# A change to a kernel

A Trainium2 kernel in Tile. Each change is traced through the code before it is run; then its result is given, and at the end why.

## The inputs

From the reference program:

~~~python
D_MODEL = 1024
BATCH = 1
SEQ = 2048
DEPTH = 1
CHUNK = 64
MEM_LEN = 256
FOX_HEADS = 8
FOX_HEAD_DIM = 64
FOX_WIDTH = FOX_HEADS * FOX_HEAD_DIM
POOL_WIDTH = D_MODEL - FOX_WIDTH
POOL_WINDOWS = (2, 4, 8, 16)
POOL_GROUPS = len(POOL_WINDOWS)
POOL_GROUP_DIM = POOL_WIDTH // POOL_GROUPS
IN_COLS = 3 * FOX_WIDTH + POOL_WIDTH + FOX_HEADS
MEM_HEADS = 4
MEM_HEAD_DIM = 128
MEM_WIDTH = MEM_HEADS * MEM_HEAD_DIM
D_FF = ((-(-8 * D_MODEL // 3) + 255) // 256) * 256
Q_BLOCK = 128
EPS = 1e-6
kernel_name = "fox_pool_hybrid_encoder"
_drawn_inputs = setup_inputs
def setup_inputs(seed: int = 0) -> dict:
    key = jax.random.key(seed)
    ks = jax.random.split(key, 24)
    f32 = jnp.float32
    D = D_MODEL
    def nrm(k, shape, fan_in):
        return jax.random.normal(k, shape, f32) * (fan_in ** -0.5)
    def gain(k, shape):
        return 1.0 + 0.05 * jax.random.normal(k, shape, f32)
    return {
        "x": jax.random.normal(ks[0], (BATCH, SEQ, D), f32),
        "mem": jax.random.normal(ks[1], (BATCH, MEM_LEN, D), f32),
        "g_mix": gain(ks[2], (DEPTH, D)),
        "w_in": nrm(ks[3], (DEPTH, D, IN_COLS), D),
        "b_forget": 3.0 + 0.5 * jax.random.normal(ks[4], (DEPTH, FOX_HEADS), f32),
        "g_q_fox": gain(ks[5], (DEPTH, FOX_HEAD_DIM)),
        "g_k_fox": gain(ks[6], (DEPTH, FOX_HEAD_DIM)),
        "w_pool": nrm(ks[7], (DEPTH, POOL_GROUPS, POOL_GROUP_DIM, POOL_GROUP_DIM), POOL_GROUP_DIM),
        "pool_scale": gain(ks[8], (DEPTH, POOL_WIDTH)),
        "w_out": nrm(ks[9], (DEPTH, D, D), D),
        "g_mem_q": gain(ks[10], (DEPTH, D)),
        "g_mem_kv": gain(ks[11], (DEPTH, D)),
        "w_mem_q": nrm(ks[12], (DEPTH, D, MEM_WIDTH), D),
        "w_mem_kv": nrm(ks[13], (DEPTH, D, 2 * MEM_WIDTH), D),
        "g_q_mem": gain(ks[14], (DEPTH, MEM_HEAD_DIM)),
        "g_k_mem": gain(ks[15], (DEPTH, MEM_HEAD_DIM)),
        "w_mem_out": nrm(ks[16], (DEPTH, MEM_WIDTH, D), MEM_WIDTH),
        "g_ffn": gain(ks[17], (DEPTH, D)),
        "w_gate_up": nrm(ks[18], (DEPTH, D, 2 * D_FF), D),
        "w_down": nrm(ks[19], (DEPTH, D_FF, D), D_FF),
    }
def setup_inputs(seed=0):
    import zlib
    import numpy as np
    out = dict(_drawn_inputs(seed))
    spreads = {}
    factors = {'g_q_fox': 6.075,
     'g_k_fox': 5.966,
     'g_mem_q': 8.0,
     'g_mem_kv': 8.0,
     'g_q_mem': 8.0,
     'g_k_mem': 8.0,
     'g_ffn': 8.0}
    for name, (base, spread) in spreads.items():
        noise = np.random.default_rng([zlib.crc32(name.encode()), seed]).standard_normal(out[name].shape)
        drawn = base * np.exp(spread * noise) if base else spread * noise
        out[name] = __import__('jax').numpy.asarray(drawn.astype(out[name].dtype))
    for name, factor in factors.items():
        out[name] = (out[name] * factor).astype(out[name].dtype)
    return out
~~~

## The kernel

This version passes the check below. Parts that the changes do not touch are left out, as marked.

~~~python
from contextlib import ExitStack
import concourse.bass as bass
import concourse.tile as tile
from concourse import mybir
from concourse.masks import make_identity
from concourse._compat import with_exitstack
F32 = mybir.dt.float32
F32R = mybir.dt.float32r
AF = mybir.ActivationFunctionType
ALU = mybir.AluOpType
AX = mybir.AxisListType
PSUM = bass.MemoryType.PSUM
DRAM = bass.MemoryType.DRAM
P = 128
S = 2048
D = 1024
KD = D // P
# ... lines 18 to 21 left out
POOLW = D - FOXW
NG = 4
MEM = 256
MH = 4
MW = MH * P
# ... lines 27 to 34 left out
def block_kernel(ctx: ExitStack, tc: tile.TileContext, x, xT, memT, cols, rows, w_qkvf, w_p, w_pool, w_out,
                 w_mem_q, w_mem_kv, w_mem_out, w_gu, w_down, g_ffn_row, out):
# ... lines 37 to 39 left out
    act, dve, pool, pe, sp = nc.scalar, nc.vector, nc.gpsimd, nc.tensor, nc.sync
    def opened(stack, name, bufs=1, **kw):
        return stack.enter_context(tc.tile_pool(name=name, bufs=bufs, reuse_waits="tile", **kw))
    def f(ap):
        return ap.bitcast(F32)
# ... lines 45 to 49 left out
    def sub_hi(lo, src, hi, eng=None):
        (eng or dve).tensor_tensor(out=lo, in0=src, in1=f(hi), op=ALU.subtract)
    def mm3(ps, st, mv, first, last, goes_on=False):
        (sh, sl), (mh, ml) = st, mv
# ... lines 54 to 58 left out
            pool.tensor_scalar(out=ms, in0=ms, scalar1=inv_n, scalar2=EPS, op0=ALU.mult, op1=ALU.add)
        else:
            pool.tensor_scalar(out=ms, in0=ms, scalar1=EPS, scalar2=None, op0=ALU.add)
        n = ms.shape[-1]
        pool.tensor_tensor(out=outp, in0=ms, in1=mhalf[:, :n], op=ALU.pow)
    cst = opened(ctx, "cst")
    dr = opened(ctx, "dr", space=DRAM)
    colt = cst.tile([P, 32], F32, name="colt")
    sp.dma_start(colt[:], cols)
    rowt = cst.tile([P, 200], F32, name="rowt")
    g_mix, g_mem_q, g_mem_kv = (colt[:, 8 * i:8 * i + 8] for i in range(3))
    pscale, gq_mem, gk_mem = colt[:, 24:28], colt[:, 28:29], colt[:, 29:30]
    gqf, gkf, bfor = rowt[:, 0:64], rowt[:, 64:128], rowt[:, 128:136]
    pinv = rowt[:, 136:200].rearrange("p (g t) -> p g t", g=NG)
    ident = cst.tile([P, P], F32, name="ident")
    make_identity(nc, ident[:])
    ones = cst.tile([P, P], F32, name="ones")
    pool.memset(ones[:], 1.0)
    gffn = cst.tile([P, KD], F32, name="gffn")
    mhalf = cst.tile([P, 16], F32, name="mhalf")
    pool.memset(mhalf[:], -0.5)
    gqs = rowt[:, :128].rearrange("p (a d) -> p a d", a=2)
    identr = cst.tile([P, P], F32R, name="identr")
    gqm = cst.tile([P, 1], F32, name="gqm")
    def more_constants():
        dve.tensor_copy(identr[:], ident[:])
        dve.tensor_scalar(out=gqf, in0=gqf, scalar1=-(DH ** -0.5), scalar2=None, op0=ALU.mult)
        dve.tensor_scalar(out=gqm[:], in0=gq_mem, scalar1=P ** -0.5, scalar2=None, op0=ALU.mult)
    rstd = cst.tile([P, NT], F32, name="rstd")
    qkT = [dr.tile([4, P, S], F32, name=f"qkT{n}") for n in range(2 * H // 4)]
    vd = dr.tile([H, P, NT, P], F32, name="vd")
    cd = dr.tile([P, P], F32, name="cd")
    ld = [dr.tile([P, 4], F32, name=f"ld{n}") for n in range(4 * H)]
    mkvd = dr.tile([4, P, 1024], F32, name="mkvd")
# ... lines 93 to 100 stand in the diff
    hpa = opened(hps, "hpa")
    def slab(n, pl=None, dt=F32):
        n = ("qs", "kh", "kl", "cb")[n]
        return (pl or hpa).tile([P, S], dt, tag=n, name=n, bufs=1)
    xstack, lstack = ExitStack(), ExitStack()
    zp = opened(lstack, "zp")
    fl = zp.tile([P, H, NT], F32, name="fl")
    xp = opened(xstack, "xp", side="right")
    class Slots:
        def __init__(self, pl, shape, name, n):
            self.pl, self.shape, self.name = pl, shape, name
            self.free = list(range(n))
        def take(self, dt):
            n = self.free.pop(0)
            return n, self.pl.tile(self.shape, dt, tag=f"{self.name}{n}", name=f"{self.name}{n}", bufs=1)
    xsl = Slots(xp, [P, 2, B], "xl", 9)
    xlow = []
    def x_load(b, src=xTk, qs=range(4)):
        while len(xlow) > 4:
            xsl.free.append(xlow.pop(0))
        tiles = []
        for q in qs:
            n, raw = xsl.take(F32)
            sp.dma_start(raw[:], src[:, 2 * q:2 * q + 2, b * B:(b + 1) * B])
            tiles.append((n, raw))
        return tiles
    def x_split(tiles, part=None, qs=range(4), join=True):
        for q in qs:
            n, raw = tiles[q]
            hi = xp.tile([P, 2, B], F32R, tag="xhi", name="xhi", bufs=8)
            act.copy(hi[:], raw[:])
            if part is not None:
                sq = xp.tile([P, 2, B], F32, tag="xsq", name="xsq", bufs=2)[:] if q else part
                act.activation(sq, raw[:], AF.Square, scale=1.0 / 32.0)
# ... lines 135 to 140 left out
            xsl.free.append(n)
            xlow.append(m)
            tiles[q] = hi, lo
    def x_part(tiles, k):
        return tuple(t_[:, k % 2] for t_ in tiles[k // 2])
    def x_parts(tiles):
        return tuple(zip(*(x_part(tiles, k) for k in range(KD))))
    def split_gain(hi, lo, raw, gain):
        act.activation(hi, raw, AF.Copy, scale=gain)
        dve.scalar_tensor_tensor(out=lo, in0=raw, scalar=gain, in1=f(hi), op0=ALU.mult, op1=ALU.subtract)
    def split(hi, lo, raw, gain=None, eng=None):
        if gain is None:
            act.copy(hi, raw)
            sub_hi(lo, raw, hi, eng)
        else:
            split_gain(hi, lo, raw, gain)
    whi = [None] * KD
    wlo = [None] * KD
    wph = [None] * KD
    wpl = [None] * KD
    HIS = 16
    with ExitStack() as c0:
# ... lines 163 to 172 left out
        def token_rstd(ssp, outp):
            ms = xp.tile([P, 2], F32, tag="ms", name="ms", bufs=2)
# ... lines 175 to 180 left out
        kv = [[kvp.tile([P, MW], F32, name=f"kv{m}{a}") for a in range(2)] for m in range(2)]
        wk = [None] * KD
        wsl = Slots(wa, [P, WP], "wl", KD)
        w_raw = [None] * KD
        def w_in_hi(k, dt):
            return wa.tile([P, WP], dt, tag=f"wh{k}", name=f"wh{k}", bufs=1)
        def load_kv(k):
            wk[k] = w_in_hi(k, F32)[:, :2 * MW]
            sp.dma_start(wk[k], w_mem_kv[k * P:(k + 1) * P, :])
        def split_kv(k):
            t_ = slab(k % 3, dt=F32R)
            hi, lo = t_[:, :2 * MW], t_[:, 2 * MW:]
            w_ = MW if k == 0 else 2 * MW
            for c in range(0, 2 * MW, w_):
                split(hi[:, c:c + w_], lo[:, c:c + w_], wk[k][:, c:c + w_], g_mem_kv[:, k:k + 1])
            return hi, lo
        def load_w_in(k):
            n, raw = wsl.take(F32) if k < KD - 1 else (None, slab(3))
            w_raw[k] = n, raw[:, :QKVF]
            sp.dma_start(w_raw[k][1], w_qkvf[k * P:(k + 1) * P, :])
        def split_w_in(k):
# ... lines 202 to 204 left out
            split(whi[k], wlo[k], raw, g_mix[:, k:k + 1])
            wsl.free.append(n)
# ... lines 207 to 216 left out
        mpart = xp.tile([P, 2, B], F32, tag="part", name="part", bufs=1)
        mr = cst.tile([P, 2], F32, name="mr")
        for k in range(KD):
# ... lines 220 to 222 left out
            elif k < 4:
# ... lines 224 to 230 left out
            for m in range(2):
                ms_ = slice(m * P, (m + 1) * P)
                for a in range(2):
                    as_ = slice(a * MW, (a + 1) * MW)
                    mm3(kv[m][a][:], (mh[:, ms_], ml[:, ms_]), (wh[:, as_], wl[:, as_]), k == 0, k == KD - 1)
            if k < 4:
                load_kv(k + 4)
            if k == 1:
                sp.dma_start(rowt[:], rows.partition_broadcast(P))
                load_w_in(0)
            if k == 3:
                for c in range(1, KD):
# ... lines 243 to 247 left out
            if k == 5:
                part = xp.tile([P, 2, B], F32, tag="part", name="part", bufs=1)
                x_split(xt, part[:])
        split_w_in(1)
        sp.dma_start(gffn[:], g_ffn_row.rearrange("(k p) -> p k", p=P))
        mks_ = [slab(n, dt=F32R)[:].rearrange("p (a c) -> p a c", a=2) for n in (2, 0)]
        mkv = [t_[:, a] for t_ in mks_ for a in range(2)]
        mkh, mkl = (t_.rearrange("p (h m) -> p h m", h=MH) for t_ in mkv[:2])
        mvh, mvl = (t_.rearrange("p (m c) -> p m c", m=2) for t_ in mkv[2:])
        mks, msk = ([zp.tile([P, MH, P], F32, tag="st", name="mks", bufs=4) for _ in range(2)] for _ in range(2))
# ... lines 258 to 260 left out
        for n in range(2, 4):
            sp.dma_start(mkvd[n], f(mkv[n]))
        kvs.close()
        def mem_key_norms():
            for m in range(2):
                act.activation(msk[m][:], mks[m][:], AF.Square)
                ms = zp.tile([P, MH], F32, tag="mkms", name="mkms", bufs=2)
                dve.tensor_reduce(out=ms[:], in_=msk[m][:], axis=AX.X, op=ALU.add)
                rk = zp.tile([P, MH], F32, tag="mkr", name="mkr", bufs=2)
# ... lines 270 to 272 left out
        def mem_keys():
# ... lines 274 to 279 left out
            for n in range(2):
                sp.dma_start(mkvd[n], f(mkv[n]))
        with ExitStack() as c1:
            zpp = opened(xstack, "zpp", space=PSUM)
            def project(i, j, hs, ls, ns, k_outer=False):
                zps = {n: zpp.tile([P, ZC[n + 1] - ZC[n]], F32, tag="z", name="zps", bufs=4) for n in ns}
                ts = slice(j * P, (j + 1) * P)
                for k, n in ([(k, n) for k in range(KD) for n in ns] if k_outer else [(k, n) for n in ns for k in range(KD)]):
                    sl = slice(ZC[n], ZC[n + 1])
                    mm3(zps[n][:], (hs[k][:, ts], ls[k][:, ts]), (whi[k][:, sl], wlo[k][:, sl]), k == 0, k == KD - 1)
# ... lines 290 to 296 left out
            for k in range(2, KD):
# ... lines 298 to 301 left out
            def normed_heads(i, z):
# ... lines 303 to 307 left out
                sp.dma_start(vd[:, :, i, :].rearrange("h p c -> p h c"), vq[:, :1024].rearrange("p (h c) -> p h c", h=H))
# ... lines 309 to 312 left out
                ms = zp.tile([P, 2 * H], F32, tag="zms", name="zms", bufs=2)
                dve.tensor_reduce(out=ms[:], in_=qf, axis=AX.X, op=ALU.add)
                rq = zp.tile([P, 2 * H], F32, tag="zrq", name="zrq", bufs=2)
# ... lines 316 to 330 left out
            def split_heads(*st):
                gained_heads(*st)
                return head_parts(*st)
            def to_heads(i, zr, qs):
                for q in qs:
                    st = zp.tile([P, 4, P], F32, tag="st", name="st", bufs=4)
# ... lines 337 to 340 left out
                    act.copy(st[:], tp[:])
                    sp.dma_start(qkT[q][:, :, i * P:(i + 1) * P].rearrange("h p t -> p h t"), st[:])
            wp = opened(lstack, "wp")
            def project_p(hs, ls, zs, ks, gs=range(NG)):
                per = NG // len(zs)
                for k, g in ([(k, g) for k in ks for g in gs] if per == 1 else
                             [(k, g) for g in gs for k in ks]):
                    mm3(zs[g // per][:, g % per], (wph[k][:, g * P:(g + 1) * P], wpl[k][:, g * P:(g + 1) * P]),
                        (hs[k], ls[k]), k == 0, k == KD - 1)
            def put_w_p(pl, k):
                wph[k] = pl.tile([P, POOLW], F32R, name=f"wph{k}")
                wpl[k] = pl.tile([P, POOLW], F32R, name=f"wpl{k}")
            def load_w_p(k):
                if k < NPRE:
                    raw = zp.tile([P, 4, P], F32, tag="st", name="wpr", bufs=4)
                else:
                    raw = xp.tile([P, 2, B], F32, tag="xsq" if k == NPRE else "part", name="wpr",
                                  bufs=2 if k == NPRE else 1)
                w_raw[k] = raw[:].rearrange("p a c -> p (a c)")
                sp.dma_start(w_raw[k], w_p[k * P:(k + 1) * P, :])
            def split_w_p(k):
                split(wph[k][:], wpl[k][:], w_raw[k], g_mix[:, k:k + 1])
            def stat_diag(b):
                diag = xp.tile([P, 2, B], F32, tag="xsq", name="diag", bufs=2)[:, 0].rearrange("p (j t) -> p j t", j=2)
# ... lines 365 to 372 left out
            def stat_rows(rbp):
                rb = xp.tile([P, 2, B], F32, tag="xsq", name="rbs", bufs=2)[:, 0]
                act.copy(rb, rbp[:])
                return rb
            def columns(b, zs, rb, prev):
                pT = pt.tile([P, NG, HIS + B], F32, tag="pT", name="pT", bufs=2)
# ... lines 379 to 382 left out
                per = NG // len(zs)
                for i, z in enumerate(zs):
# ... lines 385 to 387 left out
            def cumulated():
                HN = H * NT
                cp = lambda n: pt.tile([P, HN], F32, name=n)
                utri, e, mn = cp("utri"), cp("fe"), cp("fmin")
                pool.affine_select(out=utri[:], in_=ones[:], pattern=[[1, P]], compare_op=ALU.is_ge, fill=0.0, base=0,
                                   channel_multiplier=-1)
                flv = fl[:].rearrange("p h i -> p (h i)")
                dve.tensor_scalar(out=mn[:], in0=flv, scalar1=0.0, scalar2=None, op0=ALU.min)
                dve.scalar_tensor_tensor(out=e[:], in0=mn[:], scalar=2.0, in1=flv, op0=ALU.mult, op1=ALU.subtract)
                act.activation(e[:], e[:], AF.Exp)
                act.activation(e[:], e[:], AF.Ln, bias=ones[:, 0:1], scale=1.0)
                dve.tensor_tensor(out=e[:], in0=mn[:], in1=e[:], op=ALU.subtract)
                yield
                tots = pt.tile([P, H, NT], F32, name="tots")
                car = pt.tile([P, H, NT], F32, name="car")
                tot = tpp.tile([P, HN], F32, tag="ss", name="tot", bufs=1)
                pe.matmul(tot[:], lhsT=ones[:], rhs=e[:], start=True, stop=True)
                dve.tensor_copy(tots[:].rearrange("p h i -> p (h i)"), tot[:])
                pool.memset(car[:], 0.0)
                for i in range(1, NT):
                    dve.tensor_tensor(out=car[:, :, i:i + 1], in0=car[:, :, i - 1:i], in1=tots[:, :, i - 1:i], op=ALU.add)
                yield
                loc = tpp.tile([P, HN], F32, tag="ss", name="loc", bufs=1)
                pe.matmul(loc[:], lhsT=utri[:], rhs=e[:], start=True, stop=True)
                dve.tensor_tensor(out=e[:], in0=loc[:], in1=car[:].rearrange("p h i -> p (h i)"), op=ALU.add)
                yield
                ctp = tpp.tile([P, P], F32, tag="ss", name="ctp", bufs=1)
                pe.transpose(ctp[:], e[:], ident[:])
                dve.tensor_copy(mn[:], ctp[:])
                sp.dma_start(cd[:], mn[:])
                yield
            NPRE = 6
            NB = S // B
            zr, st_ = None, None
            for b in range(NB):
                hs, ls = x_parts(xt)
                for j in range(2):
                    i = 2 * b + j
# ... lines 426 to 431 stand in the diff
                        for k in range(NPRE, KD):
                            load_w_p(k)
                    if i == 0:
                        zps = zps0
                    else:
                        zps = project(i, j, hs, ls, range(1))
                        if i > 1:
                            to_heads(i - 2, zr, (3,))
                        else:
                            mem_keys()
                        if j == 0:
                            ssp = token_sums(part)
                        zps.update(project(i, j, hs, ls, range(1, 4)))
                        zr = split_heads(*st_)
# ... lines 446 to 455 stand in the diff
                        to_heads(i - 1, zr, range(3))
                    st_ = normed_heads(i, z)
                    if j == 0:
                        if b + 1 < NB:
                            part = xp.tile([P, 2, B], F32, tag="part", name="part", bufs=1)
                            x_split(xt, part[:])
                        else:
# ... lines 463 to 468 stand in the diff
            project_p(*nxt, zs, range(NPRE))
            was.close()
            wp2 = opened(xstack, "wp2", side="right")
            wq_ = opened(xstack, "wo_pool", side="right")
            pt = opened(xstack, "pt", side="right")
            xt = x_load(1)
            for k in range(NPRE, KD):
                put_w_p(wp2, k)
                split_w_p(k)
            cum = cumulated()
            next(cum)
            gained_heads(*st_)
            raw_pool = zp.tile([P, NG, P], F32, tag="st", name="wr", bufs=4)
            sp.dma_start(raw_pool[:], w_pool.rearrange("g c d -> c g d"))
            x_split(xt, qs=range(2))
            wop_raw = []
            for g in range(NG):
                wop_raw.append(pt.tile([P, D], F32, tag="xr", name="wr", bufs=4))
                sp.dma_start(wop_raw[g][:], w_out[FOXW + g * P:FOXW + (g + 1) * P, :])
            project_p(*nxt, zs, range(NPRE, KD))
            pT = columns(0, zs, rb, None)
            x_split(xt, qs=range(2, 4))
            zr = head_parts(*st_)
            first.__exit__(None, None, None)
    cdr = cd[:].rearrange("(h i) t -> h (i t)", h=H)
    def load_values(h):
        v = hp.tile([P, NT, P], F32R, tag="v", name="v", bufs=2)
        sp.dma_start(f(v[:]), vd[h])
        return v
    def load_head(h, pl, queue=sp):
        qs, kh, kl = (slab(n, pl, F32R) for n in range(3))
        cb = slab(3, pl)
        queue.dma_start(f(qs[:]), qkT[h // 4][h % 4])
        for a in range(2):
# ... lines 503 to 506 left out
    with xstack:
        def split_part(pl, raw, name):
            hi = pl.tile([P, 512], F32R, name=name + "h")
            lo = pl.tile([P, 512], F32R, name=name + "l")
            split(hi[:], lo[:], raw)
            return hi, lo
        wpT = [wp2.tile([P, NG, P], F32R, name=f"wpT{c}") for c in "hl"]
        def turn_w_pool():
            tp = tpp.tile([P, NG, P], F32, tag="tp", name="tp", bufs=3)
            for g in range(NG):
                pe.transpose(tp[:, g], raw_pool[:, g], ident[:])
            for g in range(NG):
                split_gain(wpT[0][:, g], wpT[1][:, g], tp[:, g], pscale[:, g:g + 1])
        def fold_w_pool():
            for a in range(2):
                for g in range(NG):
# ... lines 523 to 525 left out
                    split(hi[:], lo[:], ps[:])
        def windows(b, pT):
            cur = pT
            mixed = pt.tile([P, NG, B], F32, tag="mixed", name="mixed")
            for st in range(NG):
                sh = 1 << st
                lead = 2 * sh - 1
                nx = pt.tile([P, NG, HIS + B], F32, tag=f"s{st % 2}", name=f"s{st}")
                dve.tensor_tensor(out=nx[:, st:, lead:], in0=cur[:, st:, lead:],
                                   in1=cur[:, st:, lead - sh:HIS + B - sh], op=ALU.add)
                dve.scalar_tensor_tensor(out=mixed[:, st], in0=nx[:, st, HIS:], scalar=1.0 / (2 * sh),
                                         in1=pT[:, st, HIS:], op0=ALU.mult, op1=ALU.subtract)
                if b == 0:
                    dve.tensor_tensor(out=mixed[:, st, :HIS], in0=nx[:, st, HIS:2 * HIS], in1=pinv[:, st],
                                      op=ALU.mult)
                    dve.tensor_tensor(out=mixed[:, st, :HIS], in0=mixed[:, st, :HIS], in1=pT[:, st, HIS:2 * HIS],
# ... lines 542 to 544 left out
        def mixed_parts(mixed):
            mxh = pt.tile([P, NG, B], F32R, tag="mxh", name="mxh", bufs=2)
            mxl = pt.tile([P, NG, B], F32R, tag="mxl", name="mxl", bufs=2)
# ... lines 548 to 550 left out
        def out_pool(b, mxh, mxl):
            for j in range(2):
                i = 2 * b + j
                ts = slice(j * P, (j + 1) * P)
                if b < NB - 1:
                    xr = pt.tile([P, D], F32, tag="xr", name="xr", bufs=4)[:]
                    sp.dma_start(xr, x[i * P:(i + 1) * P, :])
                else:
                    xr = x_last[:, j]
                for a in range(2):
                    ps = tpp.tile([P, 512], F32, tag="tp", name="oo", bufs=3)
                    for g in range(NG):
                        mm3(ps[:], (mxh[:, g, ts], mxl[:, g, ts]), (wop[g, a][0][:], wop[g, a][1][:]),
                            g == 0, g == NG - 1)
                    as_ = slice(a * 512, (a + 1) * 512)
                    dve.tensor_tensor(out=xr[:, as_], in0=ps[:], in1=xr[:, as_], op=ALU.add)
                (pool if b < NB - 1 else sp).dma_start(h1d[i][:], xr)
        with in_order():
            mixed, mxs, wop = {}, {}, {}
            for n in range(NB + 2):
                if 0 < n < NB:
                    hs, ls = nxt
                    zs = [zpp.tile([P, 2, B], F32, tag="z", name="zp", bufs=4) for _ in range(2)]
                    project_p(hs, ls, zs, range(KD), range(2))
# ... lines 575 to 579 left out
                    project_p(hs, ls, zs, range(KD), range(2, 4))
                    if n + 1 < NB:
                        xt = x_load(n + 1)
                        x_split(xt)
                    pT = columns(n, zs, rb, pT)
                    if n + 1 < NB:
                        rb = stat_rows(rbp)
                    if n <= 3:
                        next(cum)
                if n + 1 < NB:
                    nxt = x_parts(xt)
                if n == 5:
                    head0 = load_head(0, hpa)
                if n == NB:
                    lstack.close()
                    hp = opened(hps, "hp")
                    x_last = hp.tile([P, 2, D], F32, tag="v", name="xr", bufs=2)
                    sp.dma_start(x_last[:], x[(NT - 2) * P:, :].rearrange("(j p) c -> p j c", p=P))
                    v0 = load_values(0)
                if n == 2:
                    fold_w_pool()
                if n - 2 >= 0:
                    out_pool(n - 2, *mxs.pop(n - 2))
                if 0 <= n - 1 < NB:
                    mxs[n - 1] = mixed_parts(mixed.pop(n - 1))
                if n == 0:
                    rb = stat_rows(stat_bcast(stat_diag(1)))
                if n + 2 < NB:
                    diag = stat_diag(n + 2)
                if n < NB:
                    mixed[n] = windows(n, pT)
                if n == 1:
                    for a in range(2):
                        for g in range(NG):
                            wop[g, a] = split_part(wq_, wop_raw[g][:, a * 512:(a + 1) * 512], f"wop{g}{a}")
    LEAD, LAG = 22, 3
# ... lines 616 to 622 stand in the diff
        c = (wdp.tile([P, NT, P], F32R, tag="wd", name="v", bufs=1) if i == 1 else
             hp.tile([P, NT, P], F32R, tag="v", name="v", bufs=2))
        cats[i] = c[:, :NG], c[:, NG:2 * NG], f(c[:, 2 * NG:3 * NG])
        sp.dma_start(cats[i][2], catT[i // 4][:, i % 4 * P:(i % 4 + 1) * P].rearrange("(k p) t -> p k t", p=P))
    def split_cat(i):
        hi, lo, raw = cats[i]
        dve.tensor_copy(hi, raw)
        sub_hi(lo, raw, hi)
    with ExitStack() as c0:
        spool = opened(c0, "spool")
        tpool = opened(c0, "tpool")
        sps = opened(c0, "sps", space=PSUM)
        tps = opened(c0, "tps", space=PSUM)
        aps = opened(c0, "aps", space=PSUM)
        due = []
        def later(n, fn):
            due.append([n, fn])
        def tick():
            for e_ in due:
                e_[0] -= 1
            for e_ in [e_ for e_ in due if e_[0] <= 0]:
                due.remove(e_)
                e_[1]()
        def row_tile(b, g, dt):
            n, w_ = f"s{b}g{g}", min(1024, 512 * (b + 1) - 1024 * g)
            t_ = spool.tile([P, 4 * w_ + 2], dt, tag=n, name=n, bufs=1)
            if dt == F32R:
                dve.memset(f(t_[:, 4 * w_:]), 0.0)
            return t_[:, :4 * w_].rearrange("p (q c) -> p q c", q=4)
        def score_items(unit):
            h, b = unit["u"]
            qs, kh, kl, cb, v = unit["head"]
            unit["l"] = l = tpool.tile([P, 4, 2], F32, tag="l", name="l", bufs=4)
            pool.memset(l[:], 0.0)
            unit["exps"] = [[], []]
            tiles = [row_tile(b, g, F32) for g in range(b // 2 + 1)]
            for q in range(4):
                i = 4 * b + q
                n = (i + 1) * P
                s = [t_[:, q] for t_ in tiles]
# ... lines 663 to 667 left out
                for c in range(b + 1):
# ... lines 669 to 672 left out
                    for a, kk in enumerate((kh, kl)):
# ... lines 674 to 677 left out
                    if c == b:
                        ng = mx[:, 4:5] if b else mx[:, 0:1]
                        if b:
                            later(3, lambda mx=mx, ng=ng: dve.tensor_reduce(out=ng, in_=mx[:, :b + 1], axis=AX.X,
                                                                             op=ALU.min))
                        def expo(s=s, l=l, q=q, ng=ng, n=n, g=0):
                            v_ = s[g][:, :min(1024, n - 1024 * g)]
                            unit["exps"][g].append(act.activation(v_, v_, AF.Exp, bias=ng, scale=-1.0,
                                                                  accum_out=l[:, q, g:g + 1]))
                        later(EX, expo)
                        if n > 1024:
                            later(EX + X2, lambda expo=expo: expo(g=1))
                    yield True
            later(EX + X2 + INV, lambda: inverse(unit))
        def inverse(unit):
# ... lines 693 to 696 left out
            def turned_over():
                dve.reciprocal(li[:], li[:])
                sp.dma_start(ld[4 * h + b], li[:])
                later(BACK - RECIP, lambda: inverse_back(unit))
            later(RECIP, turned_over)
        def inverse_back(unit):
            h, b = unit["u"]
            unit["lb"] = lbs = tpool.tile([P, 512], F32, tag="lbs", name="lbs", bufs=3)
            sp.dma_start(lbs[:], ld[4 * h + b].rearrange("t q -> (t q)").partition_broadcast(P))
        def finish(unit, acc):
# ... lines 707 to 713 left out
            later(SCALE, lambda: scale(unit, fo))
        def scale(unit, fo):
# ... lines 716 to 720 left out
            (sp if h < H - 1 else pool).dma_start(cat, fo[:DH])
            if h < H - 1:
                later(ADDED, lambda: pool.dma_start(cat, fo[DH:], accum_op=ALU.add))
        nchunk = [0]
        def value_items(unit):
# ... lines 726 to 742 left out
            for j in range(nk):
# ... lines 744 to 748 left out
                qa = min(q0, 2)
                tp = tps.tile([P, 512], F32, tag="tp", name="tp", bufs=3)
                for q in range(q0, 4):
                    t_ = turned(tp[:, q * P:(q + 1) * P], rows[:, q, j % 8 * P:(j % 8 + 1) * P])
                    if j % 8 == 0:
                        needs(t_, exps[q])
                ph = tpool.tile([P, 512], F32R, tag="ph", name="ph", bufs=5)
                pl = tpool.tile([P, 512], F32R, tag="pl", name="pl", bufs=5)
                if qa < q0:
                    for t_ in (ph, pl):
                        pool.memset(f(t_[:, qa * P:q0 * P]), 0.0)
                sl = slice(q0 * P, 512)
                nchunk[0] += 1
                lag = LAG
                if nchunk[0] % SHARE == 0 and 0 < j < nk - 4 and not (h == H - 1 and b >= 2):
                    lag += 2
                    pf = tpool.tile([P, 512], F32, tag="pf", name="pf", bufs=2)
                    act.copy(pf[:], tp[:])
                    pool.tensor_tensor(out=ph[:], in0=pf[:], in1=ones[:, 0:1].to_broadcast([P, 512]), op=ALU.mult)
                    sub_hi(pl[:], pf[:], ph[:], pool)
                else:
                    act.copy(ph[:, sl], tp[:, sl])
                    sub_hi(pl[:, sl], tp[:, sl], ph[:, sl])
                wait.append([lag, (j, qa, ph, pl)])
                step()
                yield True
            def drain():
                step(True)
                finish(unit, acc)
            later(2, drain)
        heads = {0: (*head0, v0)}
        units = [dict(u=(h, b)) for h in range(H) for b in range(NT // 4)]
        def halves(pl):
            t_ = [slab(n, pl, F32R) for n in range(4)]
            return [(t_[n // 4][:, n % 4 * 512:(n % 4 + 1) * 512], t_[2 + n // 4][:, n % 4 * 512:(n % 4 + 1) * 512])
# ... lines 784 to 802 stand in the diff
                if b == 1 and h + 1 < H:
                    heads[h + 1] = load_head(h + 1, (hpa, hpb)[(h + 1) % 2])
                elif b == 1:
                    load_w_of()
                if b == 3 and h + 1 < H:
                    heads[h + 1] += (load_values(h + 1),)
                un["head"] = heads[h]
                yield from score_items(un)
            load_cat(0)
            later(4, lambda: split_cat(0))
            load_w_q()
        def all_values():
            for un in units:
                yield from value_items(un)
        with in_order(EN.DVE, EN.Activation):
            sg, vg = all_scores(), all_values()
            lead, more = 0, True
            while True:
                if more and lead < LEAD:
                    n = next(sg, None)
                    more = n is not None
                    lead += more
                else:
                    n = next(vg, None)
                    if n is None:
                        break
                    lead -= 1
# ... lines 830 to 837 stand in the diff
        return v_[:, :w]
    def turn(bank, src, n, hi, lo, gain=None, after=None):
        for q in range(0, n, 4):
            tp = bank()
            for e_ in range(4):
                if after is None:
                    pe.transpose(tp[:, e_], src[:, q + e_], ident[:])
                else:
                    needs(turned(tp[:, e_], src[:, q + e_]), after)
            if gain is None:
                act.copy(hi(q), tp[:])
                sub_hi(lo(q), tp[:], hi(q))
            else:
                act.activation(hi(q), tp[:], AF.Copy, scale=gain)
                dve.scalar_tensor_tensor(out=lo(q), in0=tp[:], scalar=gain, in1=f(hi(q)), op0=ALU.mult,
                                         op1=ALU.subtract)
    FT = 512
    hTd = [dr.tile([KD, P, FT], F32, name=f"hTd{n}") for n in range(S // FT)]
    actd = [[dr.tile([P, FT], F32, name=f"act{t}b{n}") for n in range(S // FT)] for t in range(NF)]
    SLABS = ("x11", "x12", "s2", "s1")
    NK = NF // 2
    wsum = [{f"t{n}": dr.tile([P, FT], F32, name=f"wt{n}k{k}") for n in range(1, 5)} for k in range(NK)]
    act_sum = [[{f"s{n}": dr.tile([P, FT], F32, name=f"as{n}k{k}p{p_}") for n in range(1, 5)} for k in range(NK)]
               for p_ in range(2)]
    late_d = {op: [dr.tile([P, FT], F32, name=f"{op}d{j}") for j in range(4)] for op in ("s3", "s4")}
    ops = {}
    def slab_op(op):
        n = SLABS.index(op)
        hi, lo = (slab(2 * (n % 2) + c, (hpa, hpb)[n // 2], F32R) for c in range(2))
        ops[op] = [(hi[:, j * FT:(j + 1) * FT], lo[:, j * FT:(j + 1) * FT]) for j in range(4)]
    def token_ops(ps_, j, raw, names, eng=dve):
        x11, x12, x21, x22 = raw
        for n, x_ in enumerate(raw):
            sp.dma_start(x_, hTd[2 * ps_ + n // 2][j + 4 * (n % 2)])
        tt = lambda o, p_, q_, op, e_=dve: e_.tensor_tensor(out=o, in0=p_, in1=q_, op=op)
        def put(nm, v):
            if nm in names:
                split(*ops[nm][j], v)
            elif nm in late_d:
# ... lines 877 to 881 left out
        tt(x21, x11, x21, ALU.subtract, eng)
# ... lines 883 to 887 left out
        tt(x12, x12, x11, ALU.subtract, eng)
# ... lines 889 to 891 left out
    def turn_normed(i, q, hn, tp, st, after=None):
# ... lines 893 to 898 left out
        dve.tensor_tensor(out=st[:], in0=tp[:], in1=gffn[:, q:q + 4].unsqueeze(2).to_broadcast([P, 4, P]), op=ALU.mult)
        pool.dma_start(hTd[i // 4][q:q + 4, :, i % 4 * P:(i % 4 + 1) * P].rearrange("k p t -> p k t"), st[:])
# ... lines 901 to 904 left out
    def word_pair():
        if not places:
            places.extend(range(8))
        t_ = pair_place(places.pop(0))
        return t_[:, 0], t_[:, 1]
    def weights_raw(t, pl, tag):
        raw = pl.tile([P, KD, 2, P], F32, tag=tag, name="graw", bufs=2 if tag == "v" else 1)
        sp.dma_start(raw[:], w_gu[t].rearrange("p (k a c) -> p k a c", k=KD, a=2))
        return raw
    def weight_ops(raw):
# ... lines 915 to 918 left out
        def put(nm, v):
            w[nm] = hi, lo = word_pair()
            split(quad(hi), quad(lo), v)
# ... lines 922 to 941 left out
    with ExitStack() as c0:
# ... lines 943 to 947 left out
        def h1t(i):
            h1 = h1p.tile([P, D], F32, tag="h1", name="h1", bufs=6)
            sp.dma_start(h1[:], h1d[i][:])
# ... lines 951 to 958 left out
        def out_fox(i, a):
            h1, (hi, lo, _) = h1s[i], cats[i]
            ps = bigp.tile([P, 512], F32, tag="mm", name="mmps", bufs=2)
            for g in range(NG):
                mm3(ps[:], (hi[:, g], lo[:, g]), wof[g, a], g == 0, g == NG - 1)
            as_ = slice(a * 512, (a + 1) * 512)
            dve.tensor_tensor(out=h1[:, as_], in0=ps[:], in1=h1[:, as_], op=ALU.add)
        def transposed(src, n, hi, lo, gain=None, tag="tp", after=None):
            turn(lambda: bigp.tile([P, 4, P], F32, tag=tag, name="tp2", bufs=2), src, n, hi, lo, gain, after)
        def query(h1):
            hT = wdp.tile([P, 2, KD, P], F32R, tag="wd", name="hT", bufs=1)
# ... lines 970 to 974 left out
            transposed(h1[:].rearrange("p (k d) -> p k d", k=KD), KD, lambda q: hTh[:, q:q + 4],
                       lambda q: hTl[:, q:q + 4])
            return r, hTh, hTl
        def query_norm(r, hTh, hTl):
            ps = bigp.tile([P, 512], F32, tag="mm", name="mmps", bufs=2)
            for k in range(KD):
                mm3(ps[:], (hTh[:, k], hTl[:, k]), wq[k], k == 0, k == KD - 1)
            mqt = ptp.tile([P, MW + 16], F32, tag="mq", name="mq", bufs=1)
            mq = mqt[:, :MW].rearrange("p (h d) -> p h d", h=MH)
            act.activation(mqt[:, :MW], ps[:], AF.Copy, scale=r[:])
# ... lines 985 to 991 left out
            return viewed(ptp, "mq", MW, pool).rearrange("p (h d) -> p h d", h=MH), done
# ... lines 993 to 997 left out
        def softmax(i, mqh, mql, late):
# ... lines 999 to 1003 left out
            pmt = ptp.tile([P, D + 16], F32, tag=f"pm{i % 2}", name="pm", bufs=1)
            pm = pmt[:, :D].rearrange("p (h m) -> p h m", h=MH)
# ... lines 1006 to 1009 left out
            eng = dve if late else pool
            done = eng.tensor_tensor(out=pm, in0=pm, in1=l4[:].unsqueeze(2).to_broadcast([P, MH, MEM]), op=ALU.mult)
            return viewed(ptp, f"pm{i % 2}", D, eng), done
# ... lines 1013 to 1030 left out
        def mem_out(i, h1, mo, a):
# ... lines 1032 to 1038 left out
            if a == 1:
# ... lines 1040 to 1043 left out
                hn = (h1p.tile([P, D], F32, tag="h1", name="hn", bufs=6) if last else
                      ptp.tile([P, D + 16], F32, tag=f"pm{i % 2}", name="hn", bufs=1))[:, :D]
# ... lines 1046 to 1050 left out
                hns[i] = (hn, None) if last else (viewed(ptp, f"pm{i % 2}", D, pool), done)
        hns = {}
        def ffn_turn(i):
            hn, after = hns.pop(i)
            own = h1p.tile([P, KD, P], F32, tag="h1", name="hst", bufs=6) if i == NT - 5 else None
            for q in range(0, KD, 4):
# ... lines 1057 to 1063 left out
        tokens = lambda n: [next(todo, None) for _ in range(n)]
        with in_order(EN.SP):
# ... lines 1066 to 1074 left out
            for job in last_parts:
                job()
            mkv = [pair_place(n)[:].rearrange("p a c -> p (a c)") for n in range(4)]
            mkh, mkl = (t_.rearrange("p (h m) -> p h m", h=MH) for t_ in mkv[:2])
            mvh, mvl = (t_.rearrange("p (m c) -> p m c", m=2) for t_ in mkv[2:])
            wm = {}
            for n in range(NT + 1):
# ... lines 1082 to 1092 left out
                if n < 2:
                    for e_ in range(2 * n, 2 * n + 2):
                        sp.dma_start(f(mkv[e_]), mkvd[e_])
                elif n < 4:
                    for h in range(2 * n - 4, 2 * n - 2):
                        for a in range(2):
                            wm[h, a] = hi, lo = [w4.tile([P, 512], F32R, name=f"wm{h}{a}{c}") for c in "hl"]
                            raw = hp.tile([P, 512], F32, tag="cm", name="wmr", bufs=3)
                            sp.dma_start(raw[:], w_mem_out[h * P:(h + 1) * P, a * 512:(a + 1) * 512])
                            split(hi[:], lo[:], raw[:])
# ... lines 1103 to 1125 left out
                elif i < NT:
# ... lines 1127 to 1131 left out
                elif i < NT:
# ... lines 1133 to 1150 left out
    with hps, ExitStack() as c0:
        fb = opened(c0, "ffb")
        fps = opened(c0, "fps", space=PSUM)
        last_pair.append(fb)
# ... lines 1155 to 1157 left out
        def late_ops():
            for op in ("s4", "s3", "x22"):
                ops[op] = [tuple(fb.tile([P, FT], F32R, tag=f"{op}{c}{j}", name=f"{op}{c}{j}", bufs=1)[:]
                                 for c in "hl") for j in range(4)]
        def load_late(op):
            late_raw[op] = [temp("xr") for _ in range(4)]
            for j in range(4):
                sp.dma_start(late_raw[op][j], hTd[1][j + 4] if op == "x22" else late_d[op][j][:])
        def put_late(op):
            for j in range(4):
                split(*ops[op][j], late_raw[op][j])
        late_raw = {}
        def late_tile(i):
            halves = [temp("h2") for _ in range(2)]
            ms = fb.tile([P, 2], F32, tag="fms", name="fms", bufs=2)
            for a, hv in enumerate(halves):
                sp.dma_start(hv, h2d[i][:, a * FT:(a + 1) * FT])
# ... lines 1175 to 1196 left out
        def load_down(k):
            down_raw[k] = raw = wdp.tile([P, 4, FT], F32, tag="wd", name="wdr", bufs=1)
            for c in range(2):
                sp.dma_start(raw[:, 2 * c:2 * c + 2],
# ... lines 1201 to 1213 left out
        def gate_up(ps_, between, follow, head, turned=0):
            prev = None
            blocks = {}
            for t in range(NF + 1):
                cur = None
                if t < NF:
                    for job in between.get((t, 0), ()):
                        job()
                    w = head if t == 0 and head else weight_ops(weights_raw(t, hp, "v"))
                    for job in between.get((t, 1), ()):
                        job()
# ... lines 1225 to 1229 left out
                    for job in between.get((t, 2), ()):
                        job()
# ... lines 1232 to 1257 left out
                if cur:
# ... lines 1259 to 1261 left out
                    for job in between.get((t, 3), ()):
                        job()
# ... lines 1264 to 1269 left out
        def down(ps_, between):
# ... lines 1271 to 1281 left out
            for n, (xs, wsrc, banks, begins, to) in enumerate(products):
# ... lines 1283 to 1291 left out
                def residual(j):
                    o = temp("o")
                    rows_, cs = place(j)
                    sp.dma_start(o, h2d[rows_.start // P][:, cs])
# ... lines 1296 to 1304 left out
                for k in range(NK):
                    for job in between.get(step, ()):
                        job()
# ... lines 1308 to 1311 left out
                    sp.dma_start(raw[:, m], xs(k))
                    sp.dma_start(raw[:, m + 1], wsrc(k))
                    split(*x, raw[:, m])
                    split(*w, raw[:, m + 1])
# ... lines 1316 to 1331 left out
        with in_order(EN.SP):
# ... lines 1333 to 1336 left out
            early = {(0, 2): [lambda: put_late("s3")], (0, 3): [lambda: put_late("x22")], (1, 1): [lambda: put_late("s4")]}
            for n in range(LATE):
                early[4 + 2 * n, 1] = [lambda n=n: turns.update({n: late_tile(NT - LATE + n)})]
                for a in range(2):
                    early.setdefault((5 + 2 * n + a, 1 - a), []).append(lambda n=n, a=a: turns[n](a))
            for k in range(NK):
                early.setdefault((2 * k, 1), []).append(lambda k=k: load_down(k))
                early.setdefault((2 * k + 1, 1), []).append(lambda k=k: down_sums(k))
            def next_ops(j):
# ... lines 1346 to 1350 left out
                for _ in token_ops(1, j, [raw[:, n] for n in range(4)], OPS):
                    pass
            for ps_ in range(2):
                ops_now = dict(ops)
                after = down(ps_, {20 + 14 * j: [lambda j=j: next_ops(j)] for j in range(4)} if ps_ == 0 else {})
                gate_up(ps_, early if ps_ == 0 else {}, after, head if ps_ == 0 else None, ps_)
                for _ in after:
                    pass
def _laid_out(inp):
# ... lines 1360 to 1362 left out
    pinv = np.zeros((NG, 16), np.float32)
    for g in range(NG):
# ... lines 1365 to 1367 left out
    gu = a["w_gate_up"][0].reshape(KD, P, 2, NF, P)
    wd = a["w_down"][0]
    cols = [col(a["g_mix"][0], 8), col(a["g_mem_q"][0], 8), col(a["g_mem_kv"][0], 8),
            col(a["pool_scale"][0], 4), col(a["g_q_mem"][0], 1), col(a["g_k_mem"][0], 1), np.zeros((P, 2), np.float32)]
    rows = [a["g_q_fox"][0], a["g_k_fox"][0], a["b_forget"][0], pinv.reshape(-1)]
    arr = {
# ... lines 1374 to 1377 left out
        "w_pool": a["w_pool"][0], "w_out": a["w_out"][0], "w_mem_q": a["w_mem_q"][0],
        "w_mem_kv": a["w_mem_kv"][0], "w_mem_out": a["w_mem_out"][0],
        "w_gu": gu.transpose(3, 1, 0, 2, 4).reshape(NF, P, KD * 2 * P),
# ... lines 1381 to 1384 left out
def kernel(**inputs):
# ... lines 1386 to 1389 left out
    for name, a in _laid_out(inputs).items():
        arrays[f"in_{name}_dram"] = a
        args.append(nc.dram_tensor(f"in_{name}_dram", a.shape, mybir.dt.from_np(a.dtype), kind="ExternalInput").ap())
    args.append(nc.dram_tensor("out_0_dram", (S, D), F32, kind="ExternalOutput").ap())
# ... lines 1394 to 1396 left out
    return r.results[0]["out_0_dram"].reshape(1, S, D)
~~~

## The check

Each version is built for the chip and then run in the instruction-level simulator with its race detector on. The run must end, and the outputs must be finite and agree with the reference within bounds. A version can fail by a data race, a semaphore race, a deadlock, NaN or inf, wrong values, a read of memory that it has not written, or a refusal by the build. The simulator fills memory that was never written with NaN and refuses most reads of bytes that still belong to an earlier tile. Tile gives a tile its slot at its first write; tiles of one tag take their slots in the order in which the code first writes them, while other ready work may be reordered; a deadlock over slots is found when the kernel is built.

## Change 1, to the kernel above

~~~diff
--- before.py
+++ after.py
@@ -93,8 +93,8 @@
     catT = [dr.tile([FOXW, 512], F32, name=f"catT{n}") for n in range(4)]
     h1d = [dr.tile([P, D], F32, name=f"h1d{n}") for n in range(NT)]
     h2d = [dr.tile([P, D], F32, name=f"h2d{n}") for n in range(NT)]
-    wod = [dr.tile([P, D], F32, name=f"wod{n}") for n in range(NG)]
-    wqd = [dr.tile([2 * P, MW], F32, name=f"wqd{n}") for n in range(KD // 2)]
+    wpd = [dr.tile([2, P, 512], F32, name=f"wpd{n}") for n in range(12)]
+    wqd = [dr.tile([2 * P, MW], F32, name=f"wqd{n}") for n in range(2)]
     xTk = xT.rearrange("(k p) t -> p k t", p=P)
     B = 256
     hps = ExitStack()
@@ -426,6 +426,10 @@
                     if j == 0:
                         xt = x_load((b + 1) % NB)
                     elif b < NPRE:
+                        early = [xp.tile([P, 512], F32, tag="xsq", name="early", bufs=2)[:] for _ in range(2)]
+                        for n, raw in zip(range(2 * b, 2 * b + 2), early):
+                            sp.dma_start(raw, w_out[n // 2 * P:(n // 2 + 1) * P, n % 2 * 512:(n % 2 + 1) * 512] if n < 8 else
+                                         w_mem_q[(n - 8) * P:(n - 7) * P, :])
                         put_w_p(wp, b)
                         load_w_p(b)
                     elif b == NB - 1:
@@ -446,10 +450,8 @@
                         if j == 0:
                             token_rstd(ssp, rstd[:, i:i + 2])
                     z = scaled(i, zps)
-                    if 2 <= i < 6:
-                        sp.dma_start(wod[i - 2][:], w_out[(i - 2) * P:(i - 1) * P, :])
-                    elif 6 <= i < 10:
-                        sp.dma_start(wqd[i - 6][:], w_mem_q[2 * (i - 6) * P:2 * (i - 5) * P, :])
+                    if i in (8, 10):
+                        sp.dma_start(wqd[i // 2 - 4][:], w_mem_q[(i - 4) * P:(i - 2) * P, :])
                     if i == NT - 3:
                         rb = stat_rows(stat_bcast(stat_diag(0)))
                     if i > 0:
@@ -463,6 +465,12 @@
                             x_split(xt)
                     elif b < NPRE:
                         split_w_p(b)
+                    if j == 1 and b < NPRE:
+                        for n, raw in zip(range(2 * b, 2 * b + 2), early):
+                            hi, lo = (zp.tile([P, 512], F32R, tag="st", name=f"early{c}", bufs=4) for c in "hl")
+                            split(hi[:], lo[:], raw, None if n < 8 else g_mem_q[:, n - 8:n - 7])
+                            for c, t_ in enumerate((hi, lo)):
+                                sp.dma_start(wpd[n][c], f(t_[:]))
             nxt = x_parts(xt)
             zs = [zpp.tile([P, 2, B], F32, tag="z", name="zp", bufs=4) for _ in range(NG)]
             to_heads(NT - 2, zr, (3,))
@@ -616,7 +624,7 @@
     EX, X2, INV = 7, 2, 2
     BACK, SCALE, ADDED = 22, 12, 8
     SHARE, RECIP = 8, 4
-    rest, last_parts = [], []
+    last_parts = []
     hpb = opened(hps, "hpb")
     wof, wq, cats = {}, {}, {}
     def load_cat(i):
@@ -784,19 +792,22 @@
                         for n in range(8)]
         def load_w_of():
             for n, (hi, lo) in enumerate(halves(hpa)):
-                g, a = n // 2, n % 2
-                wof[g, a] = hi, lo
-                sp.dma_start(f(lo), wod[g][:, a * 512:(a + 1) * 512])
-                later(10 + 4 * n, lambda hi=hi, lo=lo: split(hi, lo, f(lo), eng=pool))
+                wof[n // 2, n % 2] = hi, lo
+                for c, t_ in enumerate((hi, lo)):
+                    sp.dma_start(f(t_), wpd[n][c])
         def load_w_q():
             for n, (hi, lo) in enumerate(halves(hpb)):
                 wq[n] = hi, lo
-                sp.dma_start(f(lo), wqd[n // 2][n % 2 * P:(n % 2 + 1) * P, :])
+                if n < 4:
+                    for c, t_ in enumerate((hi, lo)):
+                        sp.dma_start(f(t_), wpd[8 + n][c])
+                    continue
+                sp.dma_start(f(lo), wqd[n // 2 - 2][n % 2 * P:(n % 2 + 1) * P, :])
                 job = lambda hi=hi, lo=lo, n=n: split(hi, lo, f(lo), g_mem_q[:, n:n + 1])
-                if n < 4:
-                    later(8 + 3 * n, job)
+                if n < 6:
+                    later(8 + 4 * (n - 4), job)
                 else:
-                    (rest if n < 6 else last_parts).append(job)
+                    last_parts.append(job)
         def all_scores():
             for un in units:
                 h, b = un["u"]
@@ -830,8 +841,6 @@
                 tick()
             while due:
                 tick()
-            for job in rest:
-                job()
     def viewed(pl, tag, w, eng):
         v_ = pl.tile([P, w + 16], F32R, tag=tag, name=tag, bufs=1)
         eng.memset(f(v_[:, w:]), 0.0)
~~~

### Trace

1. The hunks in order.
   - Hunk 1: the DRAM tiles `wod` go, `wpd` (12 of `[2, P, 512]`) comes, and `wqd` shrinks from 4 to 2.
   - Hunk 2: at j = 1, b < 6, two `early` tiles of tag "xsq" (bufs 2) are loaded.
   - Hunk 3: the DRAM copies at i = 2..9 become two, at i = 8 and 10.
   - Hunk 4: the early tiles are split into "st" tiles (bufs 4) and stored in `wpd`.
   - Hunk 5: `rest` goes from the list definitions.
   - Hunk 6: `load_w_of` and `load_w_q` load ready hi/lo parts, and jobs for n = 4, 5 move to `later`.
   - Hunk 7: the final loop over `rest` goes.

2. Indices of the early loads. The loop `zip(range(2 * b, 2 * b + 2), early)` gives n = 0, 1 at b = 0, n = 6, 7 at b = 3, and n = 10, 11 at b = 5.
   - n = 0 reads `w_out[0:128, 0:512]`; n = 7 reads `w_out[384:512, 512:1024]`. The old `wod[g][:, a*512:...]` with g = n // 2, a = n % 2 held the same rows and columns.
   - n = 8 reads `w_mem_q[0:128, :]`; n = 11 reads rows 384 to 511. Each is `[128, 512]`, the shape of the tile.
   - All 12 `wpd` entries are written, n = 0..11, for c = 0 and 1.

3. Does any "xsq" tile get its first write between the early loads and their split, with both slots held? The printed users are `x_split` with a `part` (three tiles, q = 1..3), `stat_diag`, `stat_rows`, and `load_w_p` for k = 6.
   - In the loop `x_split(xt, part[:])` runs only under `if j == 0`.
   - `stat_diag(0)` runs at `i == NT - 3` = 13, so b = 6. `load_w_p(k)` for k ≥ NPRE runs at b = NB - 1 = 7. For b < 6, `load_w_p(b)` takes "st".
   - So at b = 0, i = 1: early takes both slots after the three squares of i = 0; those squares are written and consumed in code before it. The split at the end of i = 1 reads both. The next "xsq" writer is `x_split` at i = 2, after that. Trips b = 3 and b = 5 are the same; after b = 5 the next is `x_split` at i = 12.
   - The bodies of `scaled`, the middle of `normed_heads` and `token_sums` are left out, but the printed tiles of `normed_heads` are of `zp`. No held slot is waited for by an earlier instruction in code order, so the printed lines form no cycle.

4. The "st" tag, four slots. At b = 0, i = 1 the startup tiles `mks` and `msk` may still sit there. `load_w_p(0)` takes one before `mem_keys()`, unchanged by the diff; the new ones come after `mem_keys()` and after `split_w_p(0)`.
   - A middle trip, i = 7: `wpr`, one tile from `to_heads(5, zr, (3,))`, three from `to_heads(6, zr, range(3))`, then `split_w_p(3)`, then hi, lo for n = 6 and hi, lo for n = 7.
   - Each `to_heads` tile ends at its `sp.dma_start(qkT[q]...)`, and `wpr` ends at `split_w_p(b)`. All those stand before the new tiles.
   - Each new tile ends at `sp.dma_start(wpd[n][c], f(t_[:]))` in the same trip of the inner loop. At i = 8 `to_heads` reuses them after those stores.
   - Could `st_`, held from `normed_heads` to the next `split_heads`, keep "st" slots? The `vq` of `normed_heads` is wider than the tag's 512 columns and its `rq` has tag "zrq"; what `st_` holds is in lines left out. Nothing printed puts them in "st".

5. Space. The early tile is 512 fp32 = 2048 bytes, equal to `[P, 2, 256]`; the "st" tile is 512 words, equal to `[P, 4, P]`. No tag grows and none is added in SBUF.

6. Operands of the early split. `gain=None` for n < 8 runs `act.copy(hi, raw)` then a VectorE subtract with `f(hi)`. All operands are full 128-partition SBUF tiles, so both inputs start at partition 0; the Trainium skill's VectorE page warns of two SBUF inputs starting in different quadrants, which does not arise here. For n = 8..11 the gain is `g_mem_q[:, n - 8:n - 7]`, columns 0 to 3 of that view of `colt`, loaded by the first DMA of the kernel. The old job used `g_mem_q[:, n:n + 1]` with n = 0..3, the same columns. The store is F32 to F32 through `f`, so SP need not cast.

7. Names. The new loops bind `n`, `raw`, `hi`, `lo`, `c`, `t_` and `early` in the kernel's scope. Does a printed nested function read one of these as a free variable? `split`, `x_split`, `split_kv` and `put_w_p` bind their own, and the lambdas in `load_w_q` take defaults. The later `early = {...}` is a fresh binding long after b = 5. The inner `c` in the tile name is local to its generator expression.

8. `wqd`. At i = 8: `wqd[0] <- w_mem_q[4P:6P]`; at i = 10: `wqd[1] <- w_mem_q[6P:8P]`. The readers: n = 4 takes `wqd[0][0:128]`, n = 5 `wqd[0][128:256]`, n = 6 `wqd[1][0:128]`, n = 7 the rest. Rows 4P to 8P in order, and `g_mem_q[:, n:n + 1]` fits.

9. `load_w_of`, called at h = 7, b = 1. `halves(hpa)` gives hi in the slabs "qs" and "kh", lo in "kl" and "cb". Head 7 lives in `(hpa, hpb)[1]` = hpb; hpa held head 6, whose scores were all issued earlier. The hi slabs are now first written by a DMA instead of `split`, so the DMA waits on the readers of head 6, which are earlier in code order. Sixteen DMAs fill 8 hi and 8 lo quarters; every column of the four slabs is written. Is the data complete in `wpd`? The stores of hunk 4 stand in phase one, on a tracked DRAM tile, as `qkT` and `vd` are read back.
   Are the bits fit for the F32R matmul? They were written as F32R by `act.copy` and by VectorE before the store, and `f` only reinterprets, just as `load_head` loads `f(qs[:])`.

10. `load_w_q`, after the last score item. n = 0..3 fill quarters of slabs 0 and 2 from `wpd[8 + n]`; n = 4..7 load raw into quarters of slab 3 and split into slab 1 in place. In `split_gain`, ACT reads raw into hi, then VectorE reads raw and overwrites lo elementwise at the same address: the same in-place form as before. n = 4 comes due at 8 ticks, n = 5 at 12, both run by `tick()` in the loop before `while due: tick()`.
    ACT and VectorE are held to code order there. The split waits on a DMA from `wqd`, which waits on head 7's score readers, all issued before `load_w_q`. No wait points forward.

11. Removed blocks. `rest` had the n = 4, 5 jobs, now in `later`; `last_parts` keeps n = 6, 7 and still runs in the later `for job in last_parts` loop, before `wq` is used by `query_norm` in the printed order. No printed line reads `wod` or `rest`; the omitted ones cannot be checked.

12. Weighing. Indices, gains, slot order and drains all agree on the printed lines. The riskiest new access is the early "xsq" pair held across the whole of a j = 1 step; the printed condition `if j == 0` on `x_split` and the split at the end of the same step close it. The remaining doubt is a hidden user of "xsq" or "st", which would show as a deadlock. The forecast is a pass.

Verdict before the run: it passes the check (chance of passing: 86 in 100).

### Result

The version passed the check.

## Why change 1 passed

A near version deadlocked:

~~~text
DeadlockException: Deadlock detected!
Tile diag_3038 (needed by I-3039, InstTensorScalarPtr from kernel.py::366) is waiting for a slot of tag 'xsq' of pool 'xp' (bufs=2); all of that tag's slots are held by early_2916, early_2917.
If the tiles on a line above must be live at the same time, raise bufs= for their tag or give some of them another tag.
  line 1400, in kernel: with tile.TileContext(nc) as tc:
~~~

From that version to this one (the hunks that bear on the fault; 3 others are left out):

~~~diff
--- before.py
+++ after.py
@@ -426,12 +426,11 @@
                     if j == 0:
                         xt = x_load((b + 1) % NB)
-                    elif b < 7:
+                    elif b < NPRE:
                         early = [xp.tile([P, 512], F32, tag="xsq", name="early", bufs=2)[:] for _ in range(2)]
                         for n, raw in zip(range(2 * b, 2 * b + 2), early):
                             sp.dma_start(raw, w_out[n // 2 * P:(n // 2 + 1) * P, n % 2 * 512:(n % 2 + 1) * 512] if n < 8 else
                                          w_mem_q[(n - 8) * P:(n - 7) * P, :])
-                        if b < NPRE:
-                            put_w_p(wp, b)
-                            load_w_p(b)
+                        put_w_p(wp, b)
+                        load_w_p(b)
                     elif b == NB - 1:
                         for k in range(NPRE, KD):
@@ -467,5 +466,5 @@
                     elif b < NPRE:
                         split_w_p(b)
-                    if j == 1 and b < 7:
+                    if j == 1 and b < NPRE:
                         for n, raw in zip(range(2 * b, 2 * b + 2), early):
                             hi, lo = (zp.tile([P, 512], F32R, tag="st", name=f"early{c}", bufs=4) for c in "hl")
~~~

The riskiest spot is tag "xsq" (bufs=2): each `early` step takes both slots and frees them only when `split(hi[:], lo[:], raw, ...)` runs at the end of that step. Any other "xsq" tile first written in between has no slot to take.

Here `elif b < NPRE:` with `NPRE = 6` makes b = 5, i = 11 the last such step. In trips b = 0 to 5 at j = 1 the other printed "xsq" writers are absent: `x_split(xt, part[:])` runs under `if j == 0`, `load_w_p(b)` takes "st" there, and `stat_diag(0)` waits for `i == NT - 3`, which is i = 13, b = 6.

The near version had `b < 7` in both places. At b = 6, i = 13 it took both slots for `early`, then reached `rb = stat_rows(stat_bcast(stat_diag(0)))` before the split. The message says exactly this: `diag_3038` waits for 'xsq', held by `early_2916` and `early_2917`.

The deciding rule comes from the message and the code: a third live tile of a two-slot tag, standing before its holders' last readers, gets no slot if those readers cannot be moved ahead of it. Why the later split could not be moved ahead is not printed. The near version yields no program, so nothing of it reaches a chip.

The trace in hindsight. Step 3 decided it: it listed the "xsq" users, placed `stat_diag(0)` at i = 13, b = 6, and closed the pair with `if j == 0` and the split at the end of the step. Recounted, its trips hold: after i = 11 the next printed "xsq" writer is `x_split` at i = 12. 

Step 12 named the same tag and the outcome, a deadlock, that the near version met. The result settles its doubt about a hidden user of "xsq" or "st", and step 11's about left-out readers of `wod` or `rest`. Steps 3 and 4 rested in part on left-out bodies (`scaled`, `normed_heads`, `token_sums`) and said so.

To carry over. When a change holds every slot of a tag across part of a loop step, list each other first write of that tag between the load and the last read, and check the loop bound against one-off trips such as `i == NT - 3`.
